# A change to a kernel

A Trainium2 kernel in raw Bass. Each change is traced through the code before it is run; then its result is given, and at the end why.

## The inputs

From the reference program:

~~~python
D_MODEL = 1024
BATCH = 1
SEQ = 512
DEPTH = 1
DEC_BATCH = 1
DEC_SEQ = 64
PAST_LEN = 256
CHUNK = 64
Q_BLOCK = 128
A_QK_DIM = 64
A_V_DIM = 2 * A_QK_DIM
A_HEADS = D_MODEL // 256
A_WIDTH = A_HEADS * A_V_DIM
B_DIM = 64
B_HEADS = D_MODEL // 128
B_WIDTH = B_HEADS * B_DIM
MIX_WIDTH = A_WIDTH + B_WIDTH
IN_SPLITS = [A_WIDTH, 2 * A_WIDTH, 3 * A_WIDTH, 3 * A_WIDTH + B_WIDTH, 3 * A_WIDTH + 2 * B_WIDTH]
IN_COLS = 3 * A_WIDTH + 3 * B_WIDTH
N_EXPERTS = 64
TOP_K = 6
N_GROUPS = 8
TOPK_GROUPS = 4
EXPERTS_PER_GROUP = N_EXPERTS // N_GROUPS
D_EXPERT = D_MODEL // 4
D_SHARED = D_MODEL // 4
ROUTED_SCALE = 2.5
EPS = 1e-6
NEG_INF = -1e30
kernel_name = "hymba_diffattn_stickbreak_moe_adaln_stream_step"
_drawn_inputs = setup_inputs
def setup_inputs(seed: int = 0) -> dict:
    key = jax.random.key(seed)
    ks = jax.random.split(key, 26)
    f32 = jnp.float32
    nrm = lambda k, shape, s: jax.random.normal(k, shape, f32) * s
    d = D_MODEL
    return {
        'x_prompt': nrm(ks[0], (BATCH, SEQ, d), 1.0),
        'x_sample': nrm(ks[1], (DEC_BATCH, DEC_SEQ, d), 1.0),
        'cache_a_k': nrm(ks[2], (DEPTH, DEC_BATCH, PAST_LEN, A_HEADS, 2 * A_QK_DIM), 1.0),
        'cache_a_v': nrm(ks[3], (DEPTH, DEC_BATCH, PAST_LEN, A_HEADS, A_V_DIM), 1.0),
        'cache_b_k': nrm(ks[4], (DEPTH, DEC_BATCH, PAST_LEN, B_HEADS, B_DIM), 1.0),
        'cache_b_v': nrm(ks[5], (DEPTH, DEC_BATCH, PAST_LEN, B_HEADS, B_DIM), 1.0),
        'c_prompt': nrm(ks[6], (BATCH, d), 1.0),
        'c_sample': nrm(ks[7], (DEC_BATCH, d), 1.0),
        'w_ada': nrm(ks[8], (DEPTH, d, 6 * d), 0.5 * d ** -0.5),
        'b_ada': nrm(ks[9], (DEPTH, 6 * d), 0.02),
        'w_in': nrm(ks[10], (DEPTH, d, IN_COLS), d ** -0.5),
        'lam_params': nrm(ks[11], (DEPTH, 4, A_QK_DIM), 0.1),
        'g_sub_a': 1.0 + nrm(ks[12], (DEPTH, A_V_DIM), 0.02),
        'g_sub_b': 1.0 + nrm(ks[13], (DEPTH, B_DIM), 0.02),
        'w_out': nrm(ks[14], (DEPTH, MIX_WIDTH, d), MIX_WIDTH ** -0.5),
        'w_router': nrm(ks[15], (DEPTH, d, N_EXPERTS), d ** -0.5),
        'b_router': nrm(ks[16], (DEPTH, N_EXPERTS), 0.01),
        'w_gate': nrm(ks[17], (DEPTH, N_EXPERTS, d, D_EXPERT), d ** -0.5),
        'w_up': nrm(ks[18], (DEPTH, N_EXPERTS, d, D_EXPERT), d ** -0.5),
        'w_down': nrm(ks[19], (DEPTH, N_EXPERTS, D_EXPERT, d), D_EXPERT ** -0.5),
        'w_shared_gate': nrm(ks[20], (DEPTH, d, D_SHARED), d ** -0.5),
        'w_shared_up': nrm(ks[21], (DEPTH, d, D_SHARED), d ** -0.5),
        'w_shared_down': nrm(ks[22], (DEPTH, D_SHARED, d), D_SHARED ** -0.5),
        'g_final': 1.0 + nrm(ks[23], (d,), 0.02),
    }
def setup_inputs(seed=0):
    import zlib
    import numpy as np
    out = dict(_drawn_inputs(seed))
    spreads = {}
    factors = {'cache_b_k': 3.176, 'g_sub_a': 4.39, 'g_sub_b': 3.524, 'g_final': 2.908}
    for name, (base, spread) in spreads.items():
        noise = np.random.default_rng([zlib.crc32(name.encode()), seed]).standard_normal(out[name].shape)
        drawn = base * np.exp(spread * noise) if base else spread * noise
        out[name] = __import__('jax').numpy.asarray(drawn.astype(out[name].dtype))
    for name, factor in factors.items():
        out[name] = (out[name] * factor).astype(out[name].dtype)
    return out
~~~

## The kernel

This version passes the check below. Parts that the changes do not touch are left out, as marked.

~~~python
from contextlib import ExitStack
import concourse.bass as bass
from concourse import mybir
F32 = mybir.dt.float32
I32 = mybir.dt.int32
U32 = mybir.dt.uint32
ALU = mybir.AluOpType
ACT = mybir.ActivationFunctionType
AX = mybir.AxisListType.X
P = 128
D = 1024
KC = D // P
TP, TS = 512, 64
T = TP + TS
TH = T // 2
NT = TP // P + 1
ROWS = [P, P, P, P, TS]
PAST = 256
PT = PAST // P
HA, HB = 4, 8
DB = 64
NE, NG, EG = 64, 8, 8
TOPK, TOPG = 6, 4
FE = 256
EPS = 1e-6
BIG = 1e30
LAM0 = 0.8 - 0.6
ADA_FIRST = 4
SLOT = 64
NI = NE + T * TOPK // SLOT
IC = NI + 4
YK = 8
YP = 4
NONE = 1 << 14
def build(nc, x_prompt, x_sample, cache_a_k, cache_a_v, cache_b_k, cache_b_v, c_prompt, c_sample, w_ada, b_ada,
# ... lines 36 to 38 left out
    with ctx:
        sem = lambda name: ctx.enter_context(nc.semaphore(name))
        N_ARENA = 53000
        arena = ctx.enter_context(nc.sbuf_tensor("arena", [P, N_ARENA], F32))
        bank = [ctx.enter_context(nc.psum_tensor(f"bank{i}", [P, 512], F32)) for i in range(8)]
        top = [0]
        def take(n):
            top[0] += n
            assert top[0] <= N_ARENA, top[0]
            return top[0] - n
        def at(base, *shape, dt=F32):
            n = 1
            for s in shape:
                n *= s
            v = arena[:, base:base + n]
            if dt != F32:
                v = v.bitcast(dt)
            if len(shape) == 2:
                v = v.rearrange("p (a b) -> p a b", b=shape[1])
            elif len(shape) == 3:
                v = v.rearrange("p (a b c) -> p a b c", b=shape[1], c=shape[2])
            return v
        G_OUT = 6 + 12 - ADA_FIRST
# ... lines 62 to 66 left out
        X = at(a_x, NT, D)
        HT = at(a_h, KC, T)
        OA = at(a_h, NT, D)
        RING = [at(a_ring + 4096 * i, KC, 512) for i in range(3)]
        QT = at(a_att, KC, T)
        OT = QT
        a_kt = a_att + KC * T
        KT = at(a_kt, KC, T)
        a_ckt = a_kt + KC * T
        CKT = at(a_ckt, KC, PAST)
        a_v = a_ckt + KC * PAST
        V = at(a_v, NT, D)
        XN = V
        CV = at(a_v + NT * D, PT, D)
        BIAS = at(a_tmp, HA, 512)
        KO = [at(a_tmp + o, 512) for o in (2048, 2560, 3072, 5632, 6144, 6656)]
        CK = at(a_tmp + 3584, PT, D)
        a_keep = take(1536)
        SE = [at(a_tmp + 3584, 2, 512), at(a_tmp + 4608, 2, 512), at(a_keep, 2, 512)]
        JUNK = SE[2].rearrange("p a b -> p (a b)")
        WT = at(a_tmp + 5632, 2, 512)
        LK = at(a_tmp, 2, 1536)
        LS = [at(a_tmp + 6144 + 384 * i, 3, P) for i in range(2)]
        AT = at(a_tmp + 3072, 2, 1536)
        H2S = at(a_tmp, NT, D)
        SA = at(a_keep, 2, T)
        r_free = (G_OUT + 2) % 3
        r_late = [i for i in range(3) if i != r_free]
        NS = 5
        DN = [at(a_att + 4096 + 2048 * i, 2, D) for i in (3, 0, 1, 2)] + [at(a_tmp + 5120, 2, D)]
        gu_base = [a_ring + 4096 * r_late[0], a_att, a_ring + 4096 * r_late[1], a_ring + 4096 * r_free, a_h]
        GUE = [at(b, 2, KC, FE) for b in gu_base]
        GE = [w[:, 0, :, :] for w in GUE]
        UE = [w[:, 1, :, :] for w in GUE]
        WSG, WSD = RING[r_free], DN[0]
        HG = [at(a_tmp + 512 * i, 512) for i in range(2)]
        YO = [at(a_tmp + 1024 + 512 * i, 512) for i in range(2)]
        HGT = at(a_tmp + 2048, 4, 2, SLOT)
        HGS = at(a_tmp + 2560, 512)
        SI = at(a_tmp + 4224, P)
        AC = at(a_tmp + 4352, P)
        AE = at(a_tmp + 4480, 2, SLOT)
        G1 = at(a_tmp + 5120, 2, D)
        G2 = at(a_tmp + 5120, 2, D)
        GF = at(a_tmp + 3200, D)
        IDENT = at(take(P), P)
        NTRI = at(take(P), P)
        NONES = at(take(P), P)
        UP = at(take(P), P)
        ONES = at(take(P), P)
        SMT = at(take(66), 66)
        ADA_LATER = 12 - ADA_FIRST
        CTS = at(take(KC * (30 + 2 * ADA_LATER)), KC, 30 + 2 * ADA_LATER)
        CT = CTS[:, :, 2 * ADA_LATER - 2:]
        MR = at(take(512), 512)
        SELQ = at(take(2 * ADA_LATER), 2 * ADA_LATER)
        FIRST = 512 * ADA_FIRST
        ADA_AT = [a_att + FIRST * i for i in range(5)] + [a_v + NT * D, a_tmp + FIRST, a_tmp + 2 * FIRST]
        ADA = [at(b, FIRST) for b in ADA_AT]
        MOD = at(take(96), 48, 2)
        WR = at(take(KC * NE), KC, NE)
        BR = at(take(NE), NE)
        SQ = at(a_keep + 1024, 512)
        GA = at(take(2), 2)
        SS = at(take(NT), NT)
        RS = at(take(NT), NT)
        HALF = at(take(60), NT, 12)
        SUMS = at(take(NT * HA * 2), NT, HA, 2)
        MINS = at(take(6), 3, 2)
        CO = at(take(3), 3, 1)
        OS = at(take(60), NT, 12)
        OR = at(take(60), NT, 12)
        LAM = at(take(2), 2)
        NLAM = at(take(1), 1)
        SMALL = at(take(P), P)
        IDX = at(take(2 * IC), 2, IC, dt=U32)
        ICUR = at(take(4), 4, dt=U32)
        START = at(take(NE + 2), NE + 2, dt=I32)
        W6 = at(take(NT * YK), NT, YK)
        LPX = at(a_keep + 1024, 256)
        LPM = at(a_keep + 1280, 128)
        r0 = [a_att + 4096 + 4 * 2048]
        def rt(*shape, dt=F32):
            n = 1
            for s in shape:
                n *= s
            r0[0] += n
            assert r0[0] <= a_tmp
            return at(r0[0] - n, *shape, dt=dt)
        SC = rt(NT, NE)
        SEL = rt(NT, NE)
        G8 = rt(NT * NG, 8)
        GS = rt(NT, 12)
        GTOP = rt(NT, 8)
        GREP = rt(NT, 8)
        GOUT = rt(NT, 12)
        KEEP = rt(NT, NG)
        NEGK = rt(NT, NG)
        SELX = rt(NT, NE + 2)
        ETOP = rt(NT, 8)
        EREP = rt(NT, 8)
        EOUT = rt(NT, NE + 2)
        M = rt(NT, NE)
        LT = at(a_tmp + 6144, 256)
        MS = at(a_tmp + 5120, NT + 1, NE)
        COMB = rt(NT, NE)
        DEN = rt(NT)
        RDEN = rt(NT)
        NB_I = rt(NE, dt=I32)
        NB_J = rt(NE, dt=I32)
        NB = rt(NE)
        ZE = rt(NE)
        INC = rt(NE)
        STF = rt(NE + 2)
        SB = rt(NE)
        SL = rt(NT, NE)
        S8 = rt(NT, 8)
        SIDX = rt(NT, 8, dt=I32)
        COLI = rt(NT, 8, dt=I32)
        PLI = rt(NT, 8, dt=I32)
        COLF = rt(NT, 8)
        PLF = rt(NT, 8)
        RECI = rt(NT, 8, dt=I32)
        RECF = rt(NT, 8)
        ITEMS = rt(IC)
        PLACES = rt(SLOT)
        oh_base = r0[0]
        OHI = [rt(TOPK, IC) for _ in range(2)]
        OHP = [rt(TOPK, SLOT) for _ in range(2)]
        EJ = at(a_tmp + 4736, TOPK, NE)
        DIAG = at(a_tmp + 2048, 2, YP, P)
        YB = [[(0, at(a_ring, TOPK, D))],
# ... lines 199 to 202 left out
        def y_row(t, k):
            for first, part in YB[t]:
                if first <= k < first + part.shape[1]:
                    return part[0:ROWS[t], k - first, :]
        h2_rows = nc.dram_tensor("h2_rows", (T, D), F32, kind="Internal").ap()
        y_rows = nc.dram_tensor("y_rows", (T * YK, D), F32, kind="Internal").ap()
# ... lines 209 to 221 left out
        kb_done, kb_evac, new_stored = map(sem, ("kb_done", "kb_evac", "new_stored"))
# ... lines 223 to 247 left out
        def kp(w):
            return w.rearrange("(k p) n -> p k n", p=P)
        ada_v, in_v, out_v = kp(w_ada[0]), kp(w_in[0]), kp(w_out[0])
        cols = lambda v, n: v[:, :, 512 * n:512 * n + 512]
        G_IN = 0
        groups = [[(cols(in_v, n), 0, 512)] for n in range(6)]
        G_ADA = len(groups)
# ... lines 255 to 257 left out
        def ring_count(g):
            return sum(16 * len(groups[i]) for i in range(g % 3, g + 1, 3) if i)
        def used(g):
            if g < G_ADA:
                return proj_done, 5 * (g - G_IN + 1)
            return ada_done, ADA_FIRST + g - G_ADA + 1
        KEYS = [P, 2 * P, 3 * P, 4 * P, PAST + TS]
        BOFF = [384, 256, 128, 0, 128]
        UNITS = [(i, h) for i in range(NT) for h in range(HA)]
        ZO = [0, 512, 896, 1152]
        ZW = [512, 384, 256, 128]
        ZS = [(0, 512), (512, 384), (896, 384)]
        def zbank(h, j):
            b = 3 * (h % 2) + min(j, 2)
            o = 256 if j == 3 else 0
            return bank[b][:, o:o + ZW[j]]
        WOB = [(0, 1), (2, 3), (5, 6), (0, 1)]
        SGB = [(2, 3), (0, 1), (4, 5), (6, 7)]
        SDB = [(0, 1), (2, 3), (4, 5), (6, 7), (0, 0)]
        def sd_out(t, n):
            return bank[SDB[t][n]][0:P, :] if t < 4 else bank[SDB[t][n]][n * TS:n * TS + TS, :]
        def b_stat(v, h):
            return v[:, 0:4, HA + h] if h < HB else v[0:TS, 4, HA:HA + HB]
        @block.sync
        def _(sp):
# ... lines 283 to 312 left out
            def load_wide(e, j):
                sp.dma_start(GE[j], w_gate[0, bass.ds(e, 1)].rearrange("e (p k) n -> p (e k) n", k=KC)).then_inc(exp_ld[j], 16)
                sp.dma_start(UE[j], w_up[0, bass.ds(e, 1)].rearrange("e (p k) n -> p (e k) n", k=KC)).then_inc(exp_ld[j], 16)
            def load_down(e, j):
                sp.dma_start(DN[j], w_down[0, bass.ds(e, 1)].rearrange("e (f p) n -> p (e f) n", p=P)).then_inc(exp_ld[j], 16)
# ... lines 318 to 333 left out
            def refill(e, j, down):
                if down:
                    first = sp.value_load(START[0:1, bass.ds(e, 1)], min_val=1, max_val=NI)
                    sp.wait_ge(dn_done, first + 1)
                    load_down(e + (NS - 1), (j + NS - 1) % NS)
                first = sp.value_load(START[0:1, bass.ds(e + 1, 1)], min_val=1, max_val=NI)
                sp.wait_ge(gu_done, first)
                load_wide(e + NS, j)
            for j in range(NS):
                refill(j, j, j > 0)
            with sp.Fori(0, (NE - NS) // NS - 1) as g:
                for j in range(NS):
                    refill(g * NS + (j + NS), j, True)
            for e in range((NE - NS) // NS * NS, NE - NS):
                refill(e, e % NS, True)
            first = sp.value_load(START[0:1, NE - NS:NE - NS + 1], min_val=1, max_val=NI)
            sp.wait_ge(dn_done, first + 1)
# ... lines 351 to 373 left out
        def _(pool):
            n = [0]
            def chain(ins):
                n[0] += 1
                ins.then_inc(pool_s, 1)
                pool.wait_ge(pool_s, n[0])
# ... lines 380 to 382 left out
            pool.memset(NONES, -1.0)
            pool.memset(ONES, 1.0)
            chain(pool.memset(HALF, -0.5))
            pool.affine_select(out=IDENT, in_=IDENT, compare_op=ALU.not_equal, fill=1.0, base=0, pattern=[[-1, P]], channel_multiplier=1)
            pool.affine_select(out=NTRI, in_=NTRI, compare_op=ALU.is_ge, fill=0.0, base=0, pattern=[[-1, P]], channel_multiplier=1)
            pool.affine_select(out=UP, in_=UP, compare_op=ALU.is_gt, fill=0.0, base=0, pattern=[[1, P]], channel_multiplier=-1)
            pool.iota(BIAS[:, 0, :], pattern=[[-1, 512]], base=384, channel_multiplier=1, allow_small_or_imprecise_dtypes=True).then_inc(pool_c, 1)
            pool.wait_ge(ms_ready, 1)
            pool.tensor_tensor(RS, SS, HALF[:, 0, 0:NT], ALU.pow).then_inc(rs_ready, 1)
# ... lines 392 to 404 left out
            def b_rms(h):
                pool.wait_ge(osb_ready, h + 1)
                pool.tensor_tensor(b_stat(OR, h), b_stat(OS, h), b_stat(HALF, h), ALU.pow).then_inc(orb_ready, 1)
# ... lines 408 to 422 left out
            def masks(h):
                for s in range(3):
                    pool.wait_ge(eb_done, 3 * h + s + 1)
                    if h < HB:
                        blocks = [ZO[j] for j in ([2, 3], [1], [0])[s]]
                        for o in blocks:
                            v = AT[:, h % 2, o:o + P]
                            last = pool.affine_select(out=v, in_=v, compare_op=ALU.is_gt, fill=0.0, base=0, pattern=[[1, P]], channel_multiplier=-1)
                        last.then_inc(at_ready, 1)
                    elif s == 0:
                        v = AT[0:TS, h % 2, 1024:1536].rearrange("p (h q) -> p h q", q=TS)
                        pool.affine_select(out=v, in_=v, compare_op=ALU.is_gt, fill=0.0, base=0, pattern=[[0, HB], [1, TS]], channel_multiplier=-1).then_inc(at_ready, 1)
# ... lines 435 to 454 left out
            pool.iota(RECI, pattern=[[2 * P * YK, NT], [2, 8]], base=-NONE, channel_multiplier=2 * YK)
            pool.iota(ITEMS, pattern=[[1, IC]], base=0, channel_multiplier=0, allow_small_or_imprecise_dtypes=True)
            chain(pool.iota(PLACES, pattern=[[1, SLOT]], base=0, channel_multiplier=0, allow_small_or_imprecise_dtypes=True))
            pool.tensor_copy(RECF, RECI).then_inc(rec_ready, 1)
            pool.wait_ge(sidx_ready, 1)
# ... lines 460 to 469 left out
            h2_halves = h2_rows.rearrange("t (h d) -> (t h) d", h=2)
            y_halves = y_rows.rearrange("t (h d) -> (t h) d", h=2)
            def gather(i, x, column):
                pool.tensor_copy(ICUR[:, x:x + 1], column).then_inc(cur_tok, 1)
                pool.wait_ge(cur_tok, i + 1)
                pool.sem_inc(pool_mark)
                pool.indirect_dma_start(HG[x], None, h2_halves, bass.IndirectOffsetOnAxis(ap=ICUR[:, x:x + 1], axis=0),
                                        bounds_check=2 * T - 1, oob_is_err=False).then_inc(gathered[x], 16)
            def scatter(i, x):
                pool.tensor_copy(ICUR[:, 2 + x:3 + x], IDX[:, 1, bass.ds(i, 1)]).then_inc(cur_row, 1)
                pool.wait_ge(cur_row, i + 1)
                pool.sem_inc(pool_mark)
                pool.indirect_dma_start(y_halves, bass.IndirectOffsetOnAxis(ap=ICUR[:, 2 + x:3 + x], axis=0), YO[x], None,
                                        bounds_check=2 * T * YK - 1, oob_is_err=False).then_inc(scattered[x], 16)
            gather(0, 0, IDX[:, 0, 1:2])
            gather(1, 1, IDX[:, 0, 2:3])
            pool.wait_ge(yo_ready, 1)
            for x in range(2):
                pool.indirect_dma_start(y_halves, bass.IndirectOffsetOnAxis(ap=IDX[:, 1, 0:1], axis=0), YO[x], None,
                                        bounds_check=2 * T * YK - 1, oob_is_err=False).then_inc(scattered[x], 16)
            pool.wait_ge(hg_staged, 1)
            gather(2, 0, IDX[:, 0, 3:4])
            with pool.Fori(0, pairs) as g:
                for x in range(2):
                    i = g * 2 + x
                    pool.wait_ge(hg_staged, i + 2)
                    pool.sem_inc(pool_mark)
                    gather(i + 3, 1 - x, IDX[:, 0, bass.ds(i + 4, 1)])
                    pool.wait_ge(yo_ready, i + 2)
                    pool.sem_inc(pool_mark)
                    scatter(i, x)
            pool.wait_ge(yo_ready, pairs * 2 + 2)
            pool.sem_inc(pool_mark)
            scatter(pairs * 2, 0)
            pool.wait_ge(gathered[0], (pairs + 2) * 16)
            pool.wait_ge(gathered[1], (pairs + 1) * 16)
            for t in range(NT):
                pool.wait_ge(fin_ms, t + 1)
                pool.tensor_tensor(RS[:, t:t + 1], SS[:, t:t + 1], HALF[:, 0, 0:1], ALU.pow).then_inc(fin_rs, 1)
            pool.wait_ge(new_stored, 64)
            for b, c in enumerate((2, 2, 2, 2, 1, 1)):
                pool.wait_ge(ko_stored[b], 16 * c)
        @block.tensor
        def _(pe):
            def back(src, r, b):
                for k in range(KC):
                    last = pe.transpose(bank[b + k // 4][0:r, (k % 4) * P:(k % 4 + 1) * P], src(k), IDENT)
                return last
            def turn_chunk(src, k):
                for t in range(4):
                    last = pe.transpose(bank[k % 4][:, t * P:t * P + P], src[:, t, k * P:k * P + P], IDENT)
                last.then_inc(tr_done, 1)
            def turn(src, r, half=None, sample=None, begun=0, only_prompt=False):
                for k in range(begun, KC):
                    if k == 4 and half:
                        pe.wait_ge(*half)
                    if k >= 4:
                        pe.wait_ge(tr_act if k % 2 else tr_dve, (4 if k % 2 else 5) * r + (k - 4) // 2 + 1)
                    turn_chunk(src, k)
                if not only_prompt:
                    turn_sample(src, sample)
            def turn_sample(src, sample=None, odd_apart=False):
                if sample:
                    pe.wait_ge(*sample)
                for k in range(KC):
                    b = bank[7] if odd_apart and k % 2 else bank[4]
                    last = pe.transpose(b[:, k * TS:k * TS + TS], src[0:TS, 4, k * P:k * P + P], IDENT[0:TS, 0:TS])
                last.then_inc(tr_done, 1)
            def turned(r):
                pe.wait_ge(tr_dve, 5 * (r + 1))
                pe.wait_ge(tr_act, 4 * (r + 1))
            def turned_sample():
                pe.wait_ge(tr_dve, 15)
                pe.wait_ge(tr_act, 13)
            def ada(a, g):
                n = a - ADA_FIRST
                pe.wait_ge(ring_ld[g % 3], ring_count(g))
                for k in range(KC):
                    q = k % 4
                    place = CTS[:, k, 2 * (ADA_LATER - 1 - n):2 * (ADA_LATER - 1 - n) + 32]
                    last = pe.matmul(bank[6][32 * q:32 * q + 32, :], place, RING[g % 3][:, k, :], start=(n == 0 and k < 4),
                                     stop=(n == ADA_LATER - 1 and k >= 4), skip_group_check=True, tile_position=(0, 32 * q))
                last.then_inc(ada_done, 1)
            def ada_first(k):
                pe.wait_ge(ada_ld[k], 16)
                for q in range(ADA_FIRST):
                    last = pe.matmul(bank[6][32 * q:32 * q + 32, :], CT[:, k, :], ADA[k][:, 512 * q:512 * q + 512], start=(k == 0), stop=(k == KC - 1),
                                     tile_position=(0, 32 * q))
                if k == KC - 1:
                    last.then_inc(ada_done, ADA_FIRST)
            def keep_warm(n):
                pe.matmul(bank[5][:, 0:n], ONES, BIAS[:, 1, 0:n], start=True, stop=True)
            def ada_turn_first():
                pe.wait_ge(mr_ready, ADA_FIRST)
                for m in range(4):
                    last = pe.matmul(bank[6][:, 0:32].rearrange("p (q m s) -> p q m s", m=4, s=2)[:, :, m, :], MR[:, m * P:m * P + P],
                                     IDENT.rearrange("p (q s) -> p q s", s=32)[:, :, 0:2], start=True, stop=True)
                last.then_inc(mod_mm, ADA_FIRST)
            def ada_turn_later():
                pe.wait_ge(mr_ready, 12)
                for m in range(4):
                    last = pe.matmul(bank[6][:, 0:8 * ADA_LATER].rearrange("p (g m s) -> p g m s", m=4, s=2)[:, :, m, :], MR[:, m * P:m * P + P],
                                     SELQ.rearrange("p (g s) -> p g s", s=2), start=True, stop=True)
                last.then_inc(mod_mm, ADA_LATER)
            def wide(w, src, m, a, b, chunk=None):
                for k in range(KC):
                    if chunk:
                        chunk(k)
                    lw = w[:, k, m * P:m * P + P]
                    pe.matmul(bank[a][:, 0:TH], lw, src[:, k, 0:TH], start=(k == 0), stop=(k == KC - 1))
                    last = pe.matmul(bank[b][:, 0:TH], lw, src[:, k, TH:T], start=(k == 0), stop=(k == KC - 1))
                return last
# ... lines 582 to 594 left out
            pe.wait_ge(smt_ready, 1)
            pe.matmul(bank[7][:, 0:1], ONES[0:1, :], LAM[0:1, 0:1], start=True, stop=True).then_inc(lam_bc, 1)
            ada_first(6)
            ada_first(7)
# ... lines 599 to 603 left out
                if t == 0:
                    pe.wait_ge(proj_dve if a == 0 else proj_act, 5 if a == 0 else 15)
                q = NT * a + t
                if q >= 2:
                    pe.wait_ge(kb_evac, q - 1)
                else:
                    pe.wait_ge(nlam_ready, 1)
                b = bank[5 + 2 * (q % 2)]
                r = ROWS[t]
                for m in range(4):
                    last = pe.transpose(b[0:r, m * P:m * P + P], KT[:, 4 * a + m, t * P:t * P + r], IDENT)
                last.then_inc(kb_done, 1)
            def ready(k):
                pe.wait_ge(in0_ld[k // 2], 16)
                pe.wait_ge(ht_act if k % 2 else ht_dve, k // 2 + 1)
            for n in range(6):
                g = G_IN + n
                if g:
                    pe.wait_ge(ring_ld[g % 3], ring_count(g))
                w = RING[g % 3]
                before, base = (proj_dve if n % 2 == 0 else proj_act), 5 * ((n - 1) // 2)
                own, own_base = (proj_act if n % 2 == 0 else proj_dve), 5 * (n // 2)
                for t in range(NT if n % 3 == 2 else 4):
                    if n % 3 < 2:
                        if t >= 2:
                            pe.wait_ge(own, own_base + t - 1)
                        elif n == 3:
                            pe.wait_ge(before, base + 2 * t + 2)
                        elif n:
                            pe.wait_ge(before, base + (3 if t == 0 else 5))
                        wide(w, HT, t, 2 * (t % 2), 2 * (t % 2) + 1, ready if n == t == 0 else None).then_inc(proj_done, 2 if t == 3 else 1)
                    else:
                        pe.wait_ge(before, base + (3 if t < 2 else 5))
                        r = ROWS[t]
                        for k in range(KC):
                            if t < 4:
                                last = pe.matmul(bank[t][:, :], HT[:, k, t * P:t * P + P], w[:, k, :], start=(k == 0), stop=(k == KC - 1))
                            else:
                                for x in range(2):
                                    last = pe.matmul(bank[4][x * TS:x * TS + TS, 0:256], HT[:, k, TP:T], w[:, k, 256 * x:256 * x + 256],
                                                     start=(k == 0), stop=(k == KC - 1))
                        last.then_inc(proj_done, 1)
                        if t:
                            keys_back(n // 3, t - 1)
                if n % 3 == 2:
                    keys_back(n // 3, NT - 1)
            pe.wait_ge(ck_ld, 32)
            for j in range(PT):
                for a in range(2):
                    q = 2 * NT + 2 * j + a
                    pe.wait_ge(kb_evac, q - 1)
                    b = bank[5 + 2 * (q % 2)]
                    for m in range(4):
                        last = pe.transpose(b[:, m * P:m * P + P], CK[:, j, 512 * a + m * P:512 * a + m * P + P], IDENT)
                    last.then_inc(kb_done, 1)
            def a_scores(u):
                i, h = UNITS[u]
                r = ROWS[i]
                if u == 0:
                    pe.wait_ge(proj_dve, 15)
                    pe.wait_ge(proj_act, 15)
                if u >= 2:
                    pe.wait_ge(sa_read, 2 * (u - 1))
                if i == 4 and h == 0:
                    pe.wait_ge(kb_evac, 14)
                for m in range(2):
                    b = bank[2 * (u % 2) + m]
                    q = QT[m * DB:m * DB + DB, h, i * P:i * P + r]
                    if i < 4:
                        last = pe.matmul(b[:, 0:KEYS[i]], q, KT[m * DB:m * DB + DB, h, 0:KEYS[i]], start=True, stop=True)
                    else:
                        pe.matmul(b[0:r, 0:PAST], q, CKT[m * DB:m * DB + DB, h, :], start=True, stop=True)
                        last = pe.matmul(b[0:r, PAST:PAST + TS], q, KT[m * DB:m * DB + DB, h, TP:T], start=True, stop=True)
                last.then_inc(sa_done, 1)
            def a_turn(u):
                i, h = UNITS[u]
                r = ROWS[i]
                if u >= 2:
                    pe.wait_ge(wta_evac, u - 1)
                else:
                    pe.wait_ge(kb_evac, 14)
                pe.wait_ge(wa_ready, u + 1)
                for j in range((KEYS[i] + P - 1) // P):
                    w = min(P, KEYS[i] - j * P)
                    last = pe.transpose(bank[4 + u % 2][0:w, j * P:j * P + r], SE[u % 3][0:r, 1, j * P:j * P + w], IDENT[0:r, 0:r])
                last.then_inc(wta_done, 1)
            def a_values(u):
                i, h = UNITS[u]
                r = ROWS[i]
                nj = (KEYS[i] + P - 1) // P
                if u >= 2:
                    pe.wait_ge(oa_evac, u - 1)
                pe.wait_ge(wta_evac, u + 1)
                for j in range(nj):
                    w = min(P, KEYS[i] - j * P)
                    v = V[:, j, h * P:h * P + P] if i < 4 else (CV[:, j, h * P:h * P + P] if j < PT else V[0:TS, 4, h * P:h * P + P])
                    last = pe.matmul(bank[6 + u % 2][0:r, 0:P], WT[0:w, u % 2, j * P:j * P + r], v, start=(j == 0), stop=(j == nj - 1))
                last.then_inc(pva_done, 1)
            pe.wait_ge(cv_ld, 32)
            for u in range(len(UNITS) + 3):
                if u < len(UNITS):
                    a_scores(u)
                if 2 <= u <= len(UNITS) + 1:
                    a_turn(u - 2)
                if u >= 3:
                    a_values(u - 3)
            def b_scores(h):
                if h == 0:
                    pe.wait_ge(oa_evac, len(UNITS))
                else:
                    pe.wait_ge(eb_done, 3 * (h if h < HB else HB - 1))
                for j in ((2, 3, 1, 0) if h < HB else (2, 1, 0)):
                    if h < HB:
                        for g in (h, h + 1):
                            o = g % 2 * DB
                            last = pe.matmul(zbank(g, j), KT[o:o + DB, 4 + h // 2, j * P:j * P + P], QT[o:o + DB, 4 + h // 2, j * P:TP],
                                             start=(j < 3), stop=True, skip_group_check=True)
                            if j != 2:
                                last.then_inc(z_done, 1)
                    else:
                        r = P if j < PT else TS
                        for x, g in enumerate((0, 2, 4, 6, 1, 3, 5, 7)):
                            o = g % 2 * DB
                            if x == 4:
                                last.then_inc(z_half, 1)
                                pe.wait_ge(z_half, 3 - j)
                            k = CKT[o:o + DB, 4 + g // 2, j * P:j * P + P] if j < PT else KT[o:o + DB, 4 + g // 2, TP:T]
                            last = pe.matmul(bank[3 * (h % 2) + j][0:r, g * TS:g * TS + TS], k, QT[o:o + DB, 4 + g // 2, TP:T],
                                             start=(g == 0), stop=True, skip_group_check=True)
                        last.then_inc(z_done, 1)
            def b_sums(h):
                for j in ((3, 2, 1, 0) if h < HB else (2, 1, 0)):
                    s = min(j, 2)
                    pe.wait_ge(lk_ready, 3 * h + 3 - s)
                    if h < HB:
                        out = zbank(h, j)
                        last = pe.matmul(out, NTRI, LK[:, h % 2, ZO[j]:ZO[j] + ZW[j]], start=False, stop=True, skip_group_check=True)
                        if j < 3:
                            last = pe.matmul(out[:, P:2 * P], NONES, LK[:, h % 2, ZO[j + 1]:ZO[j + 1] + P], start=False, stop=True, skip_group_check=True)
                        if j < 2:
                            pe.wait_ge(ls_ready, 2 * h + 2 - j)
                            later = LS[h % 2][:, 0, :] if j == 1 else LS[h % 2][:, 1:3, :].rearrange("p a b -> p (a b)")
                            last = pe.matmul(out[:, 2 * P:ZW[j]], NONES, later, start=False, stop=True, skip_group_check=True)
                        if j != 3:
                            last.then_inc(p_done, 1)
                    else:
                        r = P if j < PT else TS
                        out = bank[3 * (h % 2) + j][0:r, :]
                        last = pe.matmul(out, NTRI[0:r, 0:r], LK[0:r, h % 2, j * 512:j * 512 + 512], start=False, stop=True, skip_group_check=True)
                        for l in range(j + 1, 3):
                            rl = P if l < PT else TS
                            last = pe.matmul(out, NONES[0:rl, 0:r], LK[0:rl, h % 2, l * 512:l * 512 + 512], start=False, stop=True, skip_group_check=True)
                        last.then_inc(p_done, 1)
            def b_values(h):
                if h >= 1:
                    pe.wait_ge(ob_evac, h)
                pe.wait_ge(at_ready, 3 * h + 3 if h < HB else 3 * HB + 1)
                if h < HB:
                    for i in range(4):
                        for j in range(i + 1):
                            o = ZO[j] + (i - j) * P
                            last = pe.matmul(bank[7][:, i * DB:i * DB + DB], AT[:, h % 2, o:o + P], V[:, j, 512 + h * DB:512 + h * DB + DB],
                                             start=(j == 0), stop=(j == i))
                else:
                    pe.wait_ge(eb_done, 3 * HB + 3)
                    for g in range(HB):
                        c = slice(512 + g * DB, 512 + g * DB + DB)
                        for j in range(3):
                            r = P if j < PT else TS
                            v = CV[:, j, c] if j < PT else V[0:TS, 4, c]
                            last = pe.matmul(bank[7][0:TS, g * DB:g * DB + DB], AT[0:r, h % 2, j * 512 + g * TS:j * 512 + g * TS + TS], v,
                                             start=(j == 0), stop=(j == 2))
                last.then_inc(pvb_done, 1)
            for p in range(HB // 2):
                b_scores(2 * p)
                if p:
                    b_values(2 * p - 1)
                ada(ADA_FIRST + 2 * p, G_ADA + 2 * p)
                ada(ADA_FIRST + 2 * p + 1, G_ADA + 2 * p + 1)
                b_sums(2 * p)
                b_sums(2 * p + 1)
                if p < HB // 2 - 1:
                    b_values(2 * p)
            b_scores(HB)
            b_values(HB - 2)
            ada_turn_later()
            b_values(HB - 1)
            b_sums(HB)
            b_values(HB)
            def on_rows(first, s, a, b):
                for k in range(KC):
                    last = pe.matmul(bank[(a, b)[k // 4]][:, (k % 4) * P:(k % 4 + 1) * P], MOD[:, first + k, s:s + 1].to_broadcast([P, P]), IDENT, start=True, stop=True)
                return last
            pe.wait_ge(eb_done, 3 * (HB + 1))
            pe.wait_ge(on_ready, NT)
            turn(OA, 1, half=(on_ready, NT + HB), sample=(on_ready, NT + HB + 1))
            pe.wait_ge(mod_ready, 12)
            on_rows(16, 0, 5, 6).then_inc(g1_mm, 1)
            turned(1)
            on_rows(16, 1, 7, 4).then_inc(g1_mm, 1)
            for n in range(2):
                pe.wait_ge(ring_ld[(G_OUT + n) % 3], ring_count(G_OUT + n))
            w = [RING[(G_OUT + n) % 3] for n in range(2)]
            for t in range(4):
                if t == 2:
                    pe.wait_ge(g1_ready, 1)
                if t == 3:
                    pe.wait_ge(x1_ready, 1)
                for n in range(2):
                    for k in range(KC):
                        last = pe.matmul(bank[WOB[t][n]][:, :], OT[:, k, t * P:t * P + P], w[n][:, k, :], start=(k == 0), stop=(k == KC - 1))
                last.then_inc(wo_done, 1)
# ... lines 816 to 820 left out
            pe.wait_ge(xn_ready, NT + 4)
            turn(XN, 2, only_prompt=True)
            pe.wait_ge(router_ld, 32)
            for x, k in enumerate((0, 1, 2, 3, 5, 7, 4, 6)):
# ... lines 825 to 827 left out
            last.then_inc(lt_done, 1)
            turn_sample(XN, (xn_ready, 2 * NT), odd_apart=True)
            pe.wait_ge(lt_evac, 1)
            for j in range(2):
                last = pe.transpose(bank[5][:, j * P:j * P + P], LT[:, j * P:j * P + P], IDENT)
            last.then_inc(logit_done, 1)
            def rows_back(t):
                if t >= 2:
                    pe.wait_ge(h2_evac, t - 1)
                r = ROWS[t]
                back(lambda k: HT[:, k, t * P:t * P + r], r, 0 if t % 2 == 0 else 6).then_inc(h2t_done, 1)
# ... lines 839 to 845 left out
            def shared_in(m):
                wide(WSG, HT, m, *SGB[m]).then_inc(sg_done, 1)
# ... lines 848 to 850 left out
            pe.wait_ge(h2_evac, NT)
            pe.matmul(bank[6][:, 0:NT * NE], UP, M.rearrange("p t e -> p (t e)"), start=True, stop=False)
            pe.matmul(bank[6][:, 0:NT * NE], ONES, MS[:, 0:NT, :].rearrange("p t e -> p (t e)"), start=False, stop=True)
            pe.matmul(bank[7][:, 0:NE], ONES, MS[:, NT, :], start=True, stop=True).then_inc(pos_done, 1)
            shared_in(1)
            for u in range(NT * TOPK):
# ... lines 857 to 869 left out
            def turn_in():
                for c in range(4):
                    last = pe.transpose(bank[1][:, c * P:c * P + P], HGS[:, c * P:c * P + P], IDENT)
                last.then_inc(hgt_done, 1)
            def gate_up(j):
                for k in range(KC):
                    w = GUE[j][:, :, k, :]
                    for n in range(2):
                        last = pe.matmul(bank[0][n * SLOT:n * SLOT + SLOT, 0:2 * P].rearrange("p (g f) -> p g f", f=P), HGT[:, k % 4, k // 4, :],
                                         w[:, :, n * P:n * P + P], start=(k == 0), stop=(k == KC - 1))
                last.then_inc(gu_done, 1)
            def down(j):
                for f in range(2):
                    for n in range(2):
                        last = pe.matmul(bank[3][n * SLOT:n * SLOT + SLOT, :], AE[:, f, :], DN[j][:, f, 512 * n:512 * n + 512], start=(f == 0), stop=(f == 1))
                last.then_inc(dn_done, 1)
            def turn_out():
                pe.transpose(bank[2][:, 0:P], AC, IDENT).then_inc(at_done, 1)
# ... lines 888 to 905 left out
            def experts(e, count, turns):
                lo = pe.value_load(START[0:1, bass.ds(e, 1)], min_val=0, max_val=NI - 1)
                hi = pe.value_load(START[0:1, bass.ds(e + 1, 1)], min_val=1, max_val=NI)
                for j in range(count):
                    pe.wait_ge(exp_ld[j], (turns + 1) * 48)
                    pe.sem_inc(pe_mark)
                    after = item(lo, j, (j + NS - 1) % NS, e + (j + 2) if j < count - 1 else None)
                    with pe.If_lt(pe.to_reg(lo + 1), pe.to_reg(hi)):
                        with pe.Fori(lo + 1, hi) as i:
                            item(i, j, j)
                    lo, hi = hi, after
# ... lines 917 to 928 left out
            def shared_out(t):
                r = ROWS[t]
                for f, n in ((0, 0), (1, 0), (0, 1), (1, 1)) if t < 4 else ((0, 0), (0, 1), (1, 0), (1, 1)):
                    pe.matmul(sd_out(t, n), SA[:, f, t * P:t * P + r], WSD[:, f, 512 * n:512 * n + 512], start=(f == 0), stop=False)
            def routed_out(t):
                r = ROWS[t]
                pe.wait_ge(diag_ready, t + 1)
                pe.wait_ge(yb_ld[t], 16 * len(YB[t]))
                for k in range(YP):
                    for n in range(2):
                        last = pe.matmul(sd_out(t, n), DIAG[0:r, t % 2, k, 0:r], y_row(t, k)[:, 512 * n:512 * n + 512], start=False, stop=(k == YP - 1))
                last.then_inc(sd_done, 1)
# ... lines 941 to 956 left out
            def chain(ins):
                n[0] += 1
                ins.then_inc(act_s, 1)
                act.wait_ge(act_s, n[0])
            def squares(t, junk, done, before):
                r = ROWS[t]
                act.wait_ge(done, before)
                act.activation(junk[0:r, :], X[0:r, t, :], ACT.Square, accum_out=SS[0:r, t:t + 1]).then_inc(done, 1)
            def turned(r, dst, scale, shift, ks=range(1, KC, 2)):
                for k in ks:
                    act.wait_ge(tr_done, 9 * r + k + 1)
                    if scale:
                        ins = act.activation(dst[:, k, 0:TP], bank[k % 4][:, :], ACT.Identity, scale=scale(k), bias=shift(k) if shift else 0.0)
                    else:
                        ins = act.copy(dst[:, k, 0:TP], bank[k % 4][:, :])
                    ins.then_inc(tr_act, 1)
# ... lines 973 to 988 left out
            def keys_out(q):
                act.wait_ge(kb_done, q + 1)
                b = bank[5 + 2 * (q % 2)]
                if q < 2 * NT:
                    if q >= 6:
                        act.wait_ge(ko_stored[q % 6], 16)
                    r = ROWS[q % NT]
                    act.copy(KO[q % 6][0:r, :], b[0:r, :]).then_inc(kb_evac, 1)
                else:
                    j, a = divmod(q - 2 * NT, 2)
                    act.copy(CKT[:, 4 * a:4 * a + 4, j * P:j * P + P], b.rearrange("p (m c) -> p m c", c=P)).then_inc(kb_evac, 1)
# ... lines 1000 to 1019 left out
            def a_exp(u):
                i, h = UNITS[u]
                r = ROWS[i]
                for m in range(2):
                    act.wait_ge(sa_read, 2 * u + m + 1)
                    s = SE[u % 3][0:r, m, 0:KEYS[i]]
                    act.activation(s, s, ACT.Exp, scale=-1.0, bias=MINS[0:r, u % 3, m:m + 1], accum_out=SUMS[0:r, i, h, m:m + 1]).then_inc(ea_done, 1)
# ... lines 1027 to 1042 left out
            def a_out(u):
                i, h = UNITS[u]
                r = ROWS[i]
                act.wait_ge(pva_done, u + 1)
                if u:
                    act.wait_ge(oa_evac, u)
                act.activation(SQ[0:r, 0:P], bank[6 + u % 2][0:r, 0:P], ACT.Square, accum_out=OS[0:r, i, h:h + 1])
                act.copy(OA[0:r, i, h * P:h * P + P], bank[6 + u % 2][0:r, 0:P]).then_inc(oa_evac, 1)
# ... lines 1051 to 1057 left out
            def b_part(h, s):
                if h < HB:
                    return P, ZS[s][0], ZS[s][1], bank[3 * (h % 2) + s]
                return P if s < PT else TS, s * 512, 512, bank[3 * (h % 2) + s]
            def b_fade(h):
                for x, s in enumerate((2, 1, 0)):
                    r, o, w, b = b_part(h, s)
                    v = LK[0:r, h % 2, o:o + w]
                    act.wait_ge(abs_ready, 3 * h + x + 1)
                    act.activation(v, v, ACT.Exp, scale=-1.0).then_inc(fade_ready, 1)
            def b_log(h):
                for x, s in enumerate((2, 1, 0)):
                    r, o, w, b = b_part(h, s)
                    v = LK[0:r, h % 2, o:o + w]
                    act.wait_ge(fade_ready, 3 * h + x + 1)
                    act.activation(v, v, ACT.Ln, bias=1.0).then_inc(lk_ln, 1)
            def b_exp(h):
                for x, s in enumerate((2, 1, 0)):
                    r, o, w, b = b_part(h, s)
                    act.wait_ge(p_done, 3 * h + x + 1)
                    if h >= 2 and x == 0:
                        act.wait_ge(pvb_done, h - 1)
                    act.activation(AT[0:r, h % 2, o:o + w], b[0:r, 0:w], ACT.Exp).then_inc(eb_done, 1)
            def b_out(h):
                act.wait_ge(pvb_done, h + 1)
                if h < HB:
                    act.copy(OA[:, 0:4, 512 + h * DB:512 + h * DB + DB], bank[7][:, 0:4 * DB].rearrange("p (t d) -> p t d", d=DB)).then_inc(ob_evac, 1)
                else:
                    act.copy(OA[0:TS, 4, 512:D], bank[7][0:TS, :]).then_inc(ob_evac, 1)
# ... lines 1087 to 1144 left out
            def stage(i, x, count):
                act.wait_ge(gathered[x], count)
                act.copy(HGS, HG[x]).then_inc(hg_staged, 1)
# ... lines 1148 to 1172 left out
            def diagonals(t):
                if t >= 2:
                    act.wait_ge(sd_done, t - 1)
                for k in range(YP):
                    ins = act.activation(DIAG[:, t % 2, k, :], IDENT, ACT.Copy, scale=W6[:, t, k:k + 1])
                ins.then_inc(diag_ready, 1)
            def first_term(t):
                acc = y_row(t, YP)
                act.wait_ge(yb_ld[t], 16 * len(YB[t]))
                act.activation(acc, acc, ACT.Copy, scale=W6[0:ROWS[t], t, YP:YP + 1]).then_inc(yb_first, 1)
# ... lines 1183 to 1195 left out
            def chain(ins):
                n[0] += 1
                ins.then_inc(dve_s, 1)
                dve.wait_ge(dve_s, n[0])
            def mod_later():
                dve.wait_ge(mod_mm, 12)
                for a, b in ((ADA_FIRST, 8), (8, 10), (10, 12)):
                    ins = dve.scalar_tensor_tensor(out=MOD[:, 4 * a:4 * b, :], in0=bank[6][:, 8 * (a - ADA_FIRST):8 * (b - ADA_FIRST)].rearrange("p (c s) -> p c s", s=2),
                                                   scalar=float(a == 8), in1=SMT[:, 16 + 4 * a:16 + 4 * b].unsqueeze(2).to_broadcast([P, 4 * (b - a), 2]),
                                                   op0=ALU.add, op1=ALU.add)
                ins.then_inc(mod_ready, ADA_LATER)
            def mod_first():
                dve.wait_ge(mod_mm, ADA_FIRST)
                for x in range(2):
                    ins = dve.scalar_tensor_tensor(out=MOD[:, 8 * x:8 * x + 8, :], in0=bank[6][:, 16 * x:16 * x + 16].rearrange("p (c s) -> p c s", s=2),
                                                   scalar=float(x), in1=SMT[:, 16 + 8 * x:24 + 8 * x].unsqueeze(2).to_broadcast([P, 8, 2]),
                                                   op0=ALU.add, op1=ALU.add)
                ins.then_inc(mod_ready, ADA_FIRST)
            def means(t0, t1):
                dve.tensor_scalar(SS[:, t0:t1], SS[:, t0:t1], 1.0 / D, EPS, ALU.mult, ALU.add).then_inc(ms_ready, 1)
            def norm(t):
                r = ROWS[t]
                dve.tensor_scalar(XN[0:r, t, :], X[0:r, t, :], RS[0:r, t:t + 1], None, ALU.mult).then_inc(xn_ready, 1)
# ... lines 1219 to 1297 left out
            def a_read(u):
                i, h = UNITS[u]
                r, k = ROWS[i], KEYS[i]
                dve.wait_ge(sa_done, u + 1)
                if u >= 3:
                    dve.wait_ge(wta_done, u - 2)
                for m in range(2):
                    dve.tensor_tensor_reduce(SE[u % 3][0:r, m, 0:k], BIAS[0:r, h, BOFF[i]:BOFF[i] + k], bank[2 * (u % 2) + m][0:r, 0:k], 1.0, 3e38,
                                             ALU.add, ALU.min, MINS[0:r, u % 3, m:m + 1]).then_inc(sa_read, 1)
            def a_weights(u):
                i, h = UNITS[u]
                r, k = ROWS[i], KEYS[i]
                dve.wait_ge(ea_done, 2 * u + 2)
                co = CO[0:r, u % 3, :]
                chain(dve.reciprocal(co, SUMS[0:r, i, h, 1:2]))
                chain(dve.tensor_scalar(co, co, SUMS[0:r, i, h, 0:1], NLAM[0:r, :], ALU.mult, ALU.mult))
                dve.scalar_tensor_tensor(out=SE[u % 3][0:r, 1, 0:k], in0=SE[u % 3][0:r, 1, 0:k], scalar=co, in1=SE[u % 3][0:r, 0, 0:k],
                                         op0=ALU.mult, op1=ALU.add).then_inc(wa_ready, 1)
# ... lines 1316 to 1320 left out
            def b_part(h, s):
                if h < HB:
                    return P, ZS[s][0], ZS[s][1], bank[3 * (h % 2) + s]
                return P if s < PT else TS, s * 512, 512, bank[3 * (h % 2) + s]
            def b_abs(h):
                for x, s in enumerate((2, 1, 0)):
                    r, o, w, b = b_part(h, s)
                    dve.wait_ge(z_done, 6 * (h // 2) + 2 * x + h % 2 + 1 if h < HB else 3 * HB + x + 1)
                    if h >= 2 and x == 0:
                        dve.wait_ge(p_done, 3 * (h - 1))
                    dve.tensor_scalar(LK[0:r, h % 2, o:o + w].bitcast(I32), b[0:r, 0:w].bitcast(I32), 0x7FFFFFFF, None,
                                      ALU.bitwise_and).then_inc(abs_ready, 1)
# ... lines 1333 to 1348 left out
            def a_mean():
                dve.wait_ge(oa_evac, len(UNITS))
                s0 = SUMS[:, :, :, 0]
                chain(dve.scalar_tensor_tensor(out=s0, in0=s0, scalar=EPS * P, in1=s0, op0=ALU.mult, op1=ALU.mult))
                chain(dve.tensor_tensor(OS[:, :, 0:HA], OS[:, :, 0:HA], s0, ALU.add))
                dve.tensor_scalar(OS[:, :, 0:HA], OS[:, :, 0:HA], 1.0 / P, None, ALU.mult).then_inc(osa_ready, 1)
            def a_norm(t):
                dve.wait_ge(ora_ready, 1)
                r = ROWS[t]
                a = OA[0:r, t, 0:512].rearrange("p (h d) -> p h d", d=P)
                dve.tensor_tensor(a, a, OR[0:r, t, 0:HA].unsqueeze(2).to_broadcast([r, HA, P]), ALU.mult).then_inc(on_ready, 1)
            def b_heads(h):
                return OA[:, 0:4, 512 + h * DB:512 + h * DB + DB] if h < HB else OA[0:TS, 4, 512:D].rearrange("p (h d) -> p h d", d=DB)
            def b_mean(h):
                dve.wait_ge(ob_evac, h + 1)
                o, m = b_heads(h), b_stat(OS, h)
                sq = (SQ[:, 0:4 * DB] if h < HB else SQ[0:TS, :]).rearrange("p (h d) -> p h d", d=DB)
                chain(dve.tensor_tensor(sq, o, o, ALU.mult))
                chain(dve.tensor_reduce(m, sq, AX, ALU.add))
                dve.tensor_scalar(m, m, 1.0 / DB, EPS, ALU.mult, ALU.add).then_inc(osb_ready, 1)
            def b_norm(h):
                dve.wait_ge(orb_ready, h + 1)
                o = b_heads(h)
                dve.tensor_tensor(o, o, b_stat(OR, h).unsqueeze(2).to_broadcast([P, 4, DB] if h < HB else [TS, HB, DB]), ALU.mult).then_inc(on_ready, 1)
# ... lines 1373 to 1526 left out
            def out_rows(i, x, count):
                dve.wait_ge(dn_done, i + 1)
                dve.wait_ge(scattered[x], count)
                dve.tensor_copy(YO[x], bank[3][:, :]).then_inc(yo_ready, 1)
# ... lines 1531 to 1552 left out
            def finish(t):
                r = ROWS[t]
                dve.wait_ge(fin_sq, t + 1)
                dve.tensor_scalar(SS[:, t:t + 1], SS[:, t:t + 1], 1.0 / D, EPS, ALU.mult, ALU.add).then_inc(fin_ms, 1)
                dve.wait_ge(fin_rs, t + 1)
                dve.scalar_tensor_tensor(out=X[0:r, t, :], in0=X[0:r, t, :], scalar=RS[0:r, t:t + 1], in1=GF[0:r, :], op0=ALU.mult, op1=ALU.mult).then_inc(y_ready, 1)
# ... lines 1559 to 1581 left out
_INS = ["x_prompt", "x_sample", "cache_a_k", "cache_a_v", "cache_b_k", "cache_b_v", "c_prompt", "c_sample", "w_ada", "b_ada",
        "w_in", "lam_params", "g_sub_a", "g_sub_b", "w_out", "w_router", "b_router", "w_gate", "w_up", "w_down",
        "w_shared_gate", "w_shared_up", "w_shared_down", "g_final"]
_OUTS = [(1, TP, D), (1, TS, D), (1, 1, TP, HA, P), (1, 1, TP, HA, P), (1, 1, TP, HB, DB), (1, 1, TP, HB, DB),
         (1, 1, TS, HA, P), (1, 1, TS, HA, P), (1, 1, TS, HB, DB), (1, 1, TS, HB, DB)]
def kernel(**inputs):
# ... lines 1588 to 1592 left out
    for name in _INS:
        a = np.ascontiguousarray(inputs[name])
        arrays[f"in_{name}"] = a
        args.append(nc.dram_tensor(f"in_{name}", a.shape, F32, kind="ExternalInput").ap())
    for i, shape in enumerate(_OUTS):
        args.append(nc.dram_tensor(f"out_{i}", shape, F32, kind="ExternalOutput").ap())
# ... lines 1599 to 1602 left out
~~~

## The check

Each version is built for the chip and then run in the instruction-level simulator with its race detector on. The run must end, and the outputs must be finite and agree with the reference within bounds. A version can fail by a data race, a semaphore race, a deadlock, NaN or inf, wrong values, a read of memory that it has not written, or a refusal by the build. The simulator fills memory that was never written with NaN and refuses most reads of bytes that still belong to an earlier tile.

## Change 1, to the kernel above

~~~diff
--- before.py
+++ after.py
@@ -522,6 +522,8 @@
             def turn(src, r, half=None, sample=None, begun=0, only_prompt=False):
                 for k in range(begun, KC):
                     if k == 4 and half:
+                        unread(5)
+                        unread(6)
                         pe.wait_ge(*half)
                     if k >= 4:
                         pe.wait_ge(tr_act if k % 2 else tr_dve, (4 if k % 2 else 5) * r + (k - 4) // 2 + 1)
@@ -656,6 +658,8 @@
                     for m in range(4):
                         last = pe.transpose(b[:, m * P:m * P + P], CK[:, j, 512 * a + m * P:512 * a + m * P + P], IDENT)
                     last.then_inc(kb_done, 1)
+            def unread(b):
+                pe.matmul(bank[b][:, :], ONES, V[:, 0, 0:512], start=True, stop=True)
             def a_scores(u):
                 i, h = UNITS[u]
                 r = ROWS[i]
@@ -666,6 +670,8 @@
                     pe.wait_ge(sa_read, 2 * (u - 1))
                 if i == 4 and h == 0:
                     pe.wait_ge(kb_evac, 14)
+                if i == 4:
+                    unread(2 * (u % 2))
                 for m in range(2):
                     b = bank[2 * (u % 2) + m]
                     q = QT[m * DB:m * DB + DB, h, i * P:i * P + r]
@@ -703,6 +709,9 @@
             for u in range(len(UNITS) + 3):
                 if u < len(UNITS):
                     a_scores(u)
+                if u == 2:
+                    for b in (6, 6, 6):
+                        unread(b)
                 if 2 <= u <= len(UNITS) + 1:
                     a_turn(u - 2)
                 if u >= 3:
@@ -722,6 +731,7 @@
                                 last.then_inc(z_done, 1)
                     else:
                         r = P if j < PT else TS
+                        unread(j)
                         for x, g in enumerate((0, 2, 4, 6, 1, 3, 5, 7)):
                             o = g % 2 * DB
                             if x == 4:
@@ -757,6 +767,8 @@
             def b_values(h):
                 if h >= 1:
                     pe.wait_ge(ob_evac, h)
+                if h >= HB - 2:
+                    unread(7)
                 pe.wait_ge(at_ready, 3 * h + 3 if h < HB else 3 * HB + 1)
                 if h < HB:
                     for i in range(4):
~~~

### Trace

1. The hunks, in order.
 - `turn`: with `half` set, at `k == 4`, `unread(5)` and `unread(6)` come before the half wait.
 - A new `unread(b)`: a matmul of `ONES` and `V[:, 0, 0:512]` into all of `bank[b]`, start and stop true.
 - `a_scores`: for `i == 4`, `unread(2 * (u % 2))`.
 - The unit loop: at `u == 2`, three `unread(6)`.
 - `b_scores`, the `h == HB` branch: `unread(j)` for j = 2, 1, 0.
 - `b_values`: for h = 6, 7, 8, `unread(7)` before the `at_ready` wait.
 - No semaphore count changes.

2. Is the new matmul legal, and are its operands written? `ONES` is [128,128] and the moving operand is [128,512], both F32. The output is 512 fp32, exactly the one bank that the Trainium skill's PSUM page allows. `V[:, 0, 0:512]` is the t = 0 result of projection n = 2, all 128 rows. `a_scores(0)` waits `proj_dve` 15 and `proj_act` 15 before any `unread`, which covers the evacuation. `ONES` already feeds the earlier `lam_bc` matmul. Both operands are settled.

3. Can `V` change underneath? `XN = V`, and the later `norm` writes it. Those rows follow the out-projection, whose `wo_done` is incremented by PE matmuls issued after every `unread`. The Trainium skill's TensorE page states that matmuls start and complete in program order. The last read of `V` is therefore finished first.

4. `a_scores`, u = 16..19. At u = 16 PE waits `sa_read` 30, and units 0..14 contribute 30. Unit 14 was the last user of banks 0 and 1, so `unread(0)` meets no reader. At u = 17, `sa_read` 32 covers unit 15 and bank 2. At u = 19, 36 covers unit 17. The real scores follow with start=True on rows 0:64, columns 0:256 and 256:320, and DVE reads only 0:320. The filler values in other columns are never read.

5. `u == 2`, bank 6 three times. Its earlier reader is `mod_first`, which precedes the modulated HT that the projections consumed. Keys use `5 + 2 * (q % 2)`, that is 5 and 7. `a_turn` uses 4 and 5. The first `a_values` into bank 6 is unit 0, issued at u = 3 with start=True. Nothing reads bank 6 between.

6. `b_scores(8)`. PE waits `eb_done` 21, so `b_exp(0..6)` is done. Head 6 was the last to use banks 0..2; head 7 is in 3..5. Does the filler set bits that spoil accumulation? It does set them, but g = 0 comes next with start=True, clearing the whole 2 KiB bank over its quadrants: four for j = 0, 1 and two for j = 2, where r = 64. Later g with start=False overwrite their own columns. Rows 64:128 of bank 2 are never read. The neighbour after the filler is the row tile at partition 0. `a_values` for i = 4 already has a K = 128 matmul followed by K = 64 at row 0 into one bank. The odd tiles still wait on `z_half`. `z_done` follows each j's last matmul, and the next filler goes to another bank.

7. `b_values`. At h = 6, `ob_evac` 6 means heads 0..5 are copied from bank 7; at h = 7 it is 7; at h = 8 it is 8. `b_out` is the only printed reader there. Each output group then begins with start=True at j = 0, so the sums do not include the filler.

8. `turn(OA, 1, half=(on_ready, 13), ...)`. Bank 5 was last used by head 7, and PE has waited `eb_done` 27, so it is clear. Bank 6 holds `ada_turn_later` in columns 0:64, which DVE's `mod_later` reads; the printed guard `pe.wait_ge(mod_ready, 12)` stands after the whole turn. Does anything earlier order that read? PE reaches `k == 4` past `eb_done` 27, which depends on `lk_ready` 27 and on `abs_ready` for head 8 from DVE. If `mod_later` runs on DVE ahead of head 8's `b_keep`, the read is ordered; if it runs later, bank 6 is open to a race. The deciding call order, and `b_keep` itself, are left out. The printed lines neither prove nor refute the order.

9. Could `turn` call `unread` before its definition? The only printed call with `half` is the r = 1 call, well after the definition. The r = 0 call is left out.

10. Weighing. All fillers but one are closed by a printed wait. The riskiest new access is `unread(6)` in `turn`; `eb_done` 27 closes it provided `mod_later` precedes head 8's `b_keep`, and the alternative is a PSUM race. No fault follows from the printed lines. The forecast is a pass, with a data race as the main alternative.

Verdict before the run: it passes the check (chance of passing: 64 in 100).

### Result

The version passed the check. It also gave the right result on a Trainium2 chip.

## Why change 1 passed

A near version failed with a data race:

~~~text
PsumBankConflict: PSUM bank conflict (core 0): PE WRITE(bank7) and the earlier Activation READ(bank7) both use PSUM bank 7, partitions 0-31, and nothing orders them: the earlier instruction is Activation instruction #55 and engine PE is only synchronized with Activation instructions through #53.
Prior Instruction I-3839 : ACT TensorCopy wait:S[kb_done]>=14 out=[dt.float32@arena_set+32896:[[53000, 128], [256, 4], [1, 128]]] in=[dt.float32@bank7_set:[[512, 128], [1, 512]]]  update:S[kb_evac]++1
[cut]
~~~

From that version to this one:

~~~diff
--- before.py
+++ after.py
@@ -711,5 +711,5 @@
                     a_scores(u)
                 if u == 2:
-                    for b in (6, 7, 6):
+                    for b in (6, 6, 6):
                         unread(b)
                 if 2 <= u <= len(UNITS) + 1:
~~~

The easiest place to break was `if u == 2:`. Its three `unread(b)` calls come before `a_turn(0)`, so before `pe.wait_ge(kb_evac, 14)`. The last cache-key transpose has q = 13 and goes to `bank[5 + 2 * (q % 2)]`, bank 7. For q = 13 PE itself waited only for `kb_evac` 12, so ACT's copy of bank 7 may still be running.

The near version wrote bank 7 there. Its message names PE's write of bank 7 and the ACT TensorCopy with `wait:S[kb_done]>=14` and `update:S[kb_evac]++1`; that is `keys_out(13)`.

`for b in (6, 6, 6):` avoids both key banks. Bank 6's next printed user is `a_values(0)` at u = 3, which starts fresh. Its printed earlier reader is `mod_first`; the lines tying that to PE are partly left out.

The other fillers follow waits: `sa_read` in `a_scores`, `eb_done` 21 in `b_scores(HB)`, `ob_evac` in `b_values`, `eb_done` 27 in `turn`. For bank 6 in `turn` that wait suffices only if `mod_later` came early enough on DVE, and its call is left out. The filler's data is never used, because the first real matmul over it in each bank has a start, and the cells that are not overwritten are not read. The deciding rule is from the Trainium skill's PSUM page, and the message reports it: two engines must not touch one bank and quadrant unordered.

The trace in hindsight. The forecast was right. Step 5 decided it: bank 6 is outside "5 and 7", the key banks, at a point where `kb_evac` 14 has not been waited.

Step 7 is false in "`b_out` is the only printed reader there": `keys_out` for odd q and `a_out` for odd u also read bank 7. They are ordered before heads by `pe.wait_ge(oa_evac, len(UNITS))`, 20, and by `kb_evac` 14.

Step 8 rested on left-out lines for when `mod_later` runs; the checker's pass reports no conflict on bank 6 there. Step 5's ordering of `mod_first` also passes through left-out lines, as does step 9's r = 0 call. Step 10 is therefore not proved by the print in "All fillers but one are closed by a printed wait": for the three at `u == 2`, too, the wait suffices only if `mod_first` came early enough on DVE, and its call is left out.

To carry over. When a filler matmul is added to PE, list the last access, read or write, of each other engine to its PSUM bank and find the waits already passed at that exact point; a wait issued one call later, here `kb_evac` 14 in `a_turn(0)`, does not protect it.
